# A change to a kernel

A Trainium2 kernel in Tile. Each change is traced through the code before it is run; then its result is given, and at the end why.

## The inputs

From the reference program:

~~~python
D_MODEL = 1024
BATCH = 1
SEQ = 256
DEPTH = 2
ROPE_THETA = 500000.0
NORM_EPS = 1e-6
Q_BLOCK = 128
MLA_HEADS = 8
MLA_NOPE_DIM = 64
MLA_ROPE_DIM = 32
MLA_QK_DIM = MLA_NOPE_DIM + MLA_ROPE_DIM
MLA_V_DIM = 64
MLA_Q_RANK = 384
MLA_KV_RANK = 256
CONV_CH = 512
CONV_WIDTH = 31
NSA_HEADS = 8
NSA_KV_GROUPS = 2
NSA_HEAD_DIM = 64
NSA_ROPE_DIM = NSA_HEAD_DIM // 4
NSA_N_BRANCH = 3
CMP_BLOCK = 32
CMP_STRIDE = 16
CMP_HIDDEN = 128
SLC_BLOCK = 64
SLC_TOP_N = 16
WINDOW = 512
NSA_Q_BLOCK = 64
FORCED_BLOCK_SCORE = 1e6
N_MIXERS = 3
D_FF = 4 * D_MODEL
IN_SPLITS = (
    MLA_Q_RANK,
    MLA_KV_RANK,
    MLA_ROPE_DIM,
    2 * CONV_CH,
    NSA_HEADS * NSA_HEAD_DIM,
    2 * NSA_N_BRANCH * NSA_KV_GROUPS * NSA_HEAD_DIM,
    NSA_N_BRANCH * NSA_HEADS,
    N_MIXERS * D_MODEL,
)
D_IN = sum(IN_SPLITS)
SPLIT_IDX = tuple(int(v) for v in np.cumsum(IN_SPLITS)[:-1])
kernel_name = "hybrid_mla_conformer_nsa_block"
~~~

The reference program's inputs, by name, type and shape:

~~~text
x: float32 [1, 256, 1024]
g_mix: float32 [2, 1024]
w_in: float32 [2, 1024, 6072]
g_cq: float32 [2, 384]
g_ckv: float32 [2, 256]
w_uq: float32 [2, 384, 768]
w_ukv: float32 [2, 256, 1024]
g_q_mla: float32 [2, 96]
g_k_mla: float32 [2, 96]
w_o_mla: float32 [2, 512, 1024]
b_glu: float32 [2, 1024]
w_dw: float32 [2, 31, 512]
b_dw: float32 [2, 512]
g_conv_ln: float32 [2, 512]
b_conv_ln: float32 [2, 512]
w_conv_out: float32 [2, 512, 1024]
b_conv_out: float32 [2, 1024]
pe_cmp_k: float32 [2, 32, 64]
pe_cmp_v: float32 [2, 32, 64]
w_cmp_k1: float32 [2, 2048, 128]
w_cmp_k2: float32 [2, 128, 64]
w_cmp_v1: float32 [2, 2048, 128]
w_cmp_v2: float32 [2, 128, 64]
g_q_nsa: float32 [2, 64]
g_k_nsa: float32 [2, 64]
w_o_nsa: float32 [2, 512, 1024]
w_out: float32 [2, 1024, 1024]
g_ffn: float32 [2, 1024]
w_ff1: float32 [2, 1024, 4096]
w_ff2: float32 [2, 4096, 1024]
~~~

## The kernel

This version passes the check below. Parts that the changes do not touch are left out, as marked.

~~~python
from contextlib import ExitStack
import numpy as np
import concourse.bass as bass
import concourse.tile as tile
from concourse import mybir
from concourse._compat import with_exitstack
F32 = mybir.dt.float32
R32 = mybir.dt.float32r
BF16 = mybir.dt.bfloat16
I32 = mybir.dt.int32
AF = mybir.ActivationFunctionType
ALU = mybir.AluOpType
AX = mybir.AxisListType
P = 128
D = 1024
T = 256
NB = T // P
DEPTH = 2
EPS = 1e-6
H = 8
QK = 96
RM = 32
RN = 16
DH = 64
# ... lines 25 to 31 stand in the diff
_o = 0
for _n, _w in _COLS:
    COL[_n] = (_o, _w)
    _o += _w
NCOL = _o
# ... lines 37 to 42 left out
NROW = _o
_CST = [("ident", 128), ("cmask", 128), ("cosm", 64), ("sinm", 64), ("cosn", 32), ("sinn", 32),
# ... lines 45 to 50 left out
NCST = _o
# ... lines 52 to 56 left out
def trunk_kernel(ctx: ExitStack, tc: tile.TileContext, A, out, depth=DEPTH, dbg=None):
    nc = tc.nc
    cp = ctx.enter_context(tc.tile_pool(name="cp", bufs=1))
    lp = ctx.enter_context(tc.tile_pool(name="lp", bufs=2))
    wp = ctx.enter_context(tc.tile_pool(name="wp", bufs=3))
    ap_ = ctx.enter_context(tc.tile_pool(name="ap", bufs=1))
# ... lines 63 to 69 stand in the diff
    PA = 6
    RB = 5
    S1 = 6
    WB = 5
    mm = nc.tensor.matmul
    act = nc.scalar.activation
# ... lines 76 to 94 stand in the diff
    nc.gpsimd.memset(onesm, 1.0 / 512)
    cosm = C("cosm").rearrange("p (b r) -> p b r", b=NB)
    sinm = C("sinm").rearrange("p (b r) -> p b r", b=NB)
    cosn = C("cosn").rearrange("p (b r) -> p b r", b=NB)
    sinn = C("sinn").rearrange("p (b r) -> p b r", b=NB)
    cmpm = C("cmpm").rearrange("p (b c) -> p b c", b=NB)
    def raw(src, n):
        r = wp.tile([P, 1024], F32, tag="raw", name="raw", bufs=RB)[:, :n]
        nc.sync.dma_start(out=r, in_=src)
        return r
    def piece(src, k, ring=0, half=0):
        n = src.shape[-1]
        r = raw(src, n)
        if ring == 0:
            hi = wp.tile([P, 1024], R32, tag="hi", name="hi", bufs=WB)[:, :n]
            lo = wp.tile([P, 1024], R32, tag="lo", name="lo", bufs=WB)[:, :n]
        else:
            if half == 0:
                ring2[0] = (ap_.tile([P, 2048], R32, tag="big", name="hi2", bufs=4),
                            ap_.tile([P, 2048], R32, tag="big", name="lo2", bufs=4))
            hi, lo = (t[:, half * 1024:half * 1024 + n] for t in ring2[0])
        act(hi, r, AF.Copy)
        tt(out=lo, in0=r, in1=hi.bitcast(F32), op=ALU.subtract)
# ... lines 118 to 125 left out
    def gemm_a(ps, ah, al, wh, wl, ks, first=True, last=True):
        n = len(ks)
        for i, (kw, ka) in enumerate(ks):
            mm(ps, lhsT=ah(ka), rhs=wh(kw), start=(first and i == 0), stop=False)
            mm(ps, lhsT=ah(ka), rhs=wl(kw), start=False, stop=False)
            mm(ps, lhsT=al(ka), rhs=wh(kw), start=False, stop=(last and i == n - 1))
    def split(hi, lo, src, tmp_shape=None):
        act(hi, src, AF.Copy)
        tt(out=lo, in0=src, in1=hi.bitcast(F32), op=ALU.subtract)
    def rsqrt(v, p, n, name):
        s = stat(n, name + "_s", I32)
        y = stat(n, name + "_y")
        h = stat(n, name + "_h")
        t = stat(n, name + "_t")
        s, y, h, t = s[:p], y[:p], h[:p], t[:p]
        ts(out=s, in0=v.bitcast(I32), scalar1=1, scalar2=None, op0=ALU.logical_shift_right)
        ts(out=h, in0=v, scalar1=-0.5, scalar2=None, op0=ALU.mult)
        ts(out=y.bitcast(I32), in0=s, scalar1=-1, scalar2=0x5f3759df, op0=ALU.mult, op1=ALU.add)
        for _ in range(3):
            if n == 1:
                ts(out=t, in0=y, scalar1=y, scalar2=h, op0=ALU.mult, op1=ALU.mult)
                ts(out=y, in0=t, scalar1=1.5, scalar2=y, op0=ALU.add, op1=ALU.mult)
            else:
                tt(out=t, in0=y, in1=y, op=ALU.mult)
# ... lines 150 to 171 stand in the diff
        for i in range(2):
            act(q, x[:, b, i * 512:(i + 1) * 512], AF.Square, accum_out=s[:, i:i + 1])
        v = stat(1, name + "_v")
        tt(out=v, in0=s[:, 0:1], in1=s[:, 1:2], op=ALU.add)
        ts(out=v, in0=v, scalar1=1.0 / D, scalar2=EPS, op0=ALU.mult, op1=ALU.add)
        return v
    def bc(ap, shape):
        return ap.broadcast_to(shape)
    def rope(X, n, half, ct, st, name, eng=None):
# ... lines 181 to 183 left out
        a = sp.tile([P, n, r], F32, tag="ra%d" % (n * r), name=name + "_ra", bufs=2)[:p]
        c = sp.tile([P, n, r], F32, tag="rb%d" % (n * r), name=name + "_rb", bufs=2)[:p]
        ctb = bc(ct.rearrange("p (o r) -> p o r", o=1), [p, n, r])
        stb = bc(st.rearrange("p (o r) -> p o r", o=1), [p, n, r])
        eng.tensor_tensor(out=a, in0=X[:, :, 0:r], in1=ctb, op=ALU.mult)
        eng.tensor_tensor(out=c[:, :, 0:half], in0=X[:, :, half:r], in1=stb[:, :, 0:half], op=ALU.mult)
        eng.tensor_tensor(out=c[:, :, half:r], in0=X[:, :, 0:half], in1=stb[:, :, half:r], op=ALU.mult)
        eng.tensor_tensor(out=X[:, :, 0:r], in0=a, in1=c, op=ALU.add)
# ... lines 192 to 200 stand in the diff
        def Rw(n):
            o, w = ROW[n]
            return rows[:, o:o + w]
        def s2(shape, name, dt=F32):
            return sp.tile(shape, dt, tag="s2", bufs=S2, name=name)
        def s1(name):
            return sp.tile([P, T], F32, tag="s1", bufs=S1, name=name)
        def pa(name, dt=F32):
            return sp.tile([P, 512], dt, tag="pa", bufs=PA, name=name)
# ... lines 210 to 215 stand in the diff
            for b in range(nb):
                nc.gpsimd.tensor_tensor(out=ct[:, b], in0=cs[:, b], in1=g, op=ALU.mult)
                nc.gpsimd.tensor_tensor(out=st[:, b], in0=sn[:, b], in1=gs, op=ALU.mult)
            return ct, st
        tq_m = table(cosm, sinm, Rw("qm"), Rw("qms"), NB, RM, "tqm")
        tk_m = table(cosm, sinm, Rw("km"), Rw("kms"), NB, RM, "tkm")
        tq_n = table(cosn, sinn, Rw("qn"), Rw("qns"), NB, RN, "tqn")
        tk_n = table(cosn, sinn, Rw("kn"), Rw("kns"), NB, RN, "tkn")
        tk_c = table(C("cosc").rearrange("p (b r) -> p b r", b=1), C("sinc").rearrange("p (b r) -> p b r", b=1),
                     Rw("kn"), Rw("kns"), 1, RN, "tkc")
        hv = lp.tile([P, 18], F32, tag="hv", name="hv", bufs=1)
# ... lines 227 to 237 stand in the diff
            for kp in range(4):
                wh, wl = piece(A["wA%d" % i][l, kp], 2)
                for b in range(NB):
                    gemm_a(ps[b][:, :n], hA(hh, b), hA(hl, b), lambda k: wh[:, k, :], lambda k: wl[:, k, :],
# ... lines 242 to 244 left out
        def take(n):
            ps = psum("mm", "psB")
            res = []
            for m in range(n):
                i = bpos[0]
                bpos[0] += 1
                wh, wl = piece(A["wB"][l, i], 8)
                o = ps[:, m * T:(m + 1) * T]
                gemm_b(o, lambda k: wh[:, k, :], lambda k: wl[:, k, :], hB(hh), hB(hl), [(k, k) for k in range(8)])
                res.append((B_TILES[i], o))
            return res, ps
        kr = ap_.tile([P, NB, 32], F32, tag="kr", name="kr")
        sg = ap_.tile([P, NB, 24], F32, tag="sg", name="sg")
        kcv = [s2([P, 4, 2, DH], "kcv") for _ in range(NB)]
# ... lines 259 to 263 left out
        ts(out=sg, in0=sg, scalar1=0.5, scalar2=0.5, op0=ALU.mult, op1=ALU.add)
        vsw = ap_.tile([P, NB, 2, P], F32, tag="vsw", name="vsw")
# ... lines 266 to 268 left out
        for b in range(NB):
            pv = psA[b].rearrange("p (z v d) -> p z v d", z=2, v=2)
# ... lines 271 to 284 left out
        ts(out=nv, in0=nst.rearrange("p b n -> p (b n)"), scalar1=1.0 / DH, scalar2=EPS, op0=ALU.mult, op1=ALU.add)
        nr = rsqrt(nv, P, 24, "nr").rearrange("p (b n) -> p b n", b=NB)
        qTn = ap_.tile([P, 4, T], F32, tag="qTn", name="qTn")
        kTn = ap_.tile([P, 2, T], F32, tag="kTn", name="kTn")
        for b in range(NB):
            tt(out=qn[b], in0=qn[b], in1=bc(col(nr[:, b, 0:8]), [P, 8, DH]), op=ALU.mult)
            tt(out=ksw[:, b], in0=ksw[:, b], in1=bc(col(nr[:, b, 8:12]), [P, 4, DH]), op=ALU.mult)
            rope(qn[b], 8, RN // 2, tq_n[0][:, b], tq_n[1][:, b], "rqn")
            rope(ksw[:, b], 4, RN // 2, tk_n[0][:, b], tk_n[1][:, b], "rkn")
            pt = psum("at", "qTn_p")
            for j in range(4):
                nc.tensor.transpose(pt[:, j * P:(j + 1) * P], qn[b][:, 2 * j:2 * j + 2].rearrange("p g d -> p (g d)"), ident)
            act(qTn[:, :, b * P:(b + 1) * P], pt.rearrange("p (j t) -> p j t", j=4), AF.Copy, scale=hv[:, 17:18])
            pt = psum("at", "kTn_p")
            for z in range(2):
                nc.tensor.transpose(pt[:, z * P:(z + 1) * P], ksw[:, b, 2 * z:2 * z + 2].rearrange("p g d -> p (g d)"), ident)
            ts(out=kTn[:, :, b * P:(b + 1) * P], in0=pt[:, :2 * P].rearrange("p (z t) -> p z t", z=2),
               scalar1=K("nk"), scalar2=None, op0=ALU.mult)
        kbd = ap_.tile([P, 32], F32, tag="kbd", name="kbd")
        vbd = ap_.tile([P, 2, DH], F32, tag="vbd", name="vbd")
        PcT = ap_.tile([P, T], F32, tag="PcT", name="PcT")
# ... lines 306 to 312 stand in the diff
                act(KD[0:64, :, b * P:(b + 1) * P], ptv[0:64], AF.Copy)
                if b == 0:
                    act(KD[64:128, :, 0:P - 1], ptv[64:128, :, 1:P], AF.Copy)
                else:
                    act(KD[64:128, :, b * P - 1:(b + 1) * P - 1], ptv[64:128], AF.Copy)
            nc.gpsimd.memset(kbd, 0.0)
            for xi, (wn, pe, w2) in enumerate((("ck1", "pek", "ck2"), ("cv1", "pev", "cv2"))):
                G = s2([P, 16, 2, 16], "G")
                nc.gpsimd.memset(G.rearrange("p a g c -> p (a g c)"), 0.0)
                for ph in range(2):
                    src = KD[:, 2 * xi:2 * xi + 2, 16 * ph:16 * ph + 240].rearrange("p g (c a u) -> p a g c u", a=8, u=2)
                    for g in range(2):
# ... lines 325 to 331 stand in the diff
                th = stat(32, "cmpt")
# ... lines 333 to 339 stand in the diff
                    kx = kx2[:, 0]
                    kq = sp.tile([P, DH], F32, tag="kq", name="kq", bufs=1)[:32]
                    cs = stat(1, "css")
                    act(kx, p2[:32, :DH], AF.Copy, scale=0.5)
                    act(kq, p2[:32, :DH], AF.Square, scale=0.5, accum_out=cs[:32])
                    cv_ = stat(1, "csv")
                    ts(out=cv_[:32], in0=cs[:32], scalar1=1.0 / DH, scalar2=EPS, op0=ALU.mult, op1=ALU.add)
                    cr = rsqrt(cv_[:32], 32, 1, "cr")
# ... lines 348 to 354 stand in the diff
                        ts(out=kbd[sl, 16 * g:16 * g + 16], in0=p3[sl, 16 * g:16 * g + 16], scalar1=K("nk")[sl],
                           scalar2=None, op0=ALU.mult)
                else:
                    s4 = stat(128, "cmps4")
                    nc.vector.tensor_copy(s4.rearrange("p (r c) -> p r c", r=4),
                                          bc(s.rearrange("p (o c) -> p o c", o=1), [P, 4, 32]))
                    mm(p2[:, :DH], lhsT=s4, rhs=K(w2), start=True, stop=True)
# ... lines 362 to 368 stand in the diff
                    mm(pS[:, o:o + 32], lhsT=qTn[:, j, b * P:(b + 1) * P], rhs=kbd, start=True, stop=True)
            Pc = sp.tile([P, NB, 8, 16], F32, tag="Pc", name="Pc", bufs=1)
            tt(out=Pc, in0=pS[:, :256].rearrange("p (b n c) -> p b n c", b=NB, c=16),
               in1=bc(cmpm.rearrange("p b (o c) -> p b o c", o=1), [P, NB, 8, 16]), op=ALU.add)
            Pcf = Pc.rearrange("p b n c -> p (b n) c")
            cmx = stat(16, "cmx")
            nc.vector.tensor_reduce(out=cmx, in_=Pcf, axis=AX.X, op=ALU.max)
            ts(out=cmx, in0=cmx, scalar1=NEG * 0.1, scalar2=None, op0=ALU.max)
            tt(out=Pcf, in0=Pcf, in1=bc(col(cmx), [P, 16, 16]), op=ALU.subtract)
            act(Pcf, Pcf, AF.Exp)
            csm = stat(16, "csm")
            nc.vector.tensor_reduce(out=csm, in_=Pcf, axis=AX.X, op=ALU.add)
            ts(out=csm, in0=csm, scalar1=1e-30, scalar2=None, op0=ALU.max)
            crc = stat(16, "crc")
            nc.vector.reciprocal(crc, csm)
            sgv = sg.rearrange("p b (g j n) -> p b j g n", g=2, n=3)
            for b in range(NB):
# ... lines 386 to 464 stand in the diff
            ch, cl = (lambda i: cq[:, i] if i < 3 else ckv[:, i - 3]), (lambda i: cq[:, 3 + i] if i < 3 else ckv[:, i - 1])
            sqs = []
            for n in (1, 2, 2):
                res, _ = take(n)
                for (nm, i), o in res:
                    g = K("gcq", i) if nm == "cq" else K("gckv", i)
                    idx = len(sqs)
                    act(ch(idx), o, AF.Copy, scale=g)
                    stt(out=cl(idx), in0=o, scalar=g, in1=ch(idx).bitcast(F32), op0=ALU.mult, op1=ALU.subtract)
                    sq = s1("csq")
# ... lines 475 to 481 stand in the diff
                        mm(pss[:, o + b:o + b + 1], lhsT=sqs[i][:, b * P:(b + 1) * P], rhs=ones[:, 0:1],
                           start=(i == i0), stop=(i == i1 - 1))
            ts(out=cms[:, 0:2], in0=pss[:, 0:2], scalar1=EPS / 384, scalar2=EPS * EPS, op0=ALU.mult, op1=ALU.add)
            ts(out=cms[:, 2:4], in0=pss[:, 2:4], scalar1=1.0 / 256, scalar2=EPS, op0=ALU.mult, op1=ALU.add)
            rkv = rsqrt(cms[:, 2:4], P, 2, "rkv")
            return ch, cl, cms, rkv
        cA = lambda f, b: (lambda k: f(k)[:, b * P:(b + 1) * P])
        def mla_prep(ch, cl, cms, rkv):
            krs = stat(2, "krs")
            krr = ap_.tile([P, NB, 32], F32, tag="krr", name="krr")
            for b in range(NB):
                kq2 = stat(32, "krq")
                act(kq2, kr[:, b, :], AF.Square, accum_out=krs[:, b:b + 1])
                nc.gpsimd.tensor_copy(krr[:, b, :], kr[:, b, :])
                rope(krr[:, b:b + 1, :], 1, RM // 2, tk_m[0][:, b], tk_m[1][:, b], "rkr", nc.gpsimd)
# ... lines 497 to 503 stand in the diff
                dv = dst[:QK, 4 * i:4 * i + 4, b * P:(b + 1) * P]
                if on_act:
                    act(dv, ptv[:QK], AF.Copy, scale=vec[:QK])
                else:
                    ts(out=dv, in0=ptv[:QK], scalar1=vec[:QK], scalar2=None, op0=ALU.mult)
            wq = [piece(A["uq"][l, k], 1) for k in range(3)]
            for b in range(NB):
                mst = stat(8, "mst")
                xq = []
                for i in range(2):
                    ps = psum("mm", "uq")
                    gemm_a(ps[:, :384], cA(ch, b), cA(cl, b), lambda k: wq[k][0][:, 0, 384 * i:384 * i + 384],
                           lambda k: wq[k][1][:, 0, 384 * i:384 * i + 384], [(k, k) for k in range(3)])
                    sq = s2([P, 4, QK], "msq")
                    act(sq.rearrange("p h d -> p (h d)"), ps[:, :384], AF.Square)
                    xq.append(s2([P, 4, QK], "xq"))
                    act(xq[i].rearrange("p h d -> p (h d)"), ps[:, :384], AF.Copy)
                    nc.vector.tensor_reduce(out=mst[:, 4 * i:4 * i + 4], in_=sq, axis=AX.X, op=ALU.add)
                mv = stat(8, "mv")
                ts(out=mv, in0=mst, scalar1=1.0 / QK, scalar2=cms[:, b:b + 1], op0=ALU.mult, op1=ALU.add)
# ... lines 524 to 529 left out
            for b in range(NB):
# ... lines 531 to 546 left out
                for i in range(2):
                    rk = col(mr[:, 4 * i:4 * i + 4])
                    xk = s2([P, 4, QK], "xk")
                    tt(out=xk[:, :, RM:], in0=kn[:, 4 * i:4 * i + 4], in1=bc(rk, [P, 4, DH]), op=ALU.mult)
                    tt(out=xk[:, :, :RM], in0=bc(krr[:, b:b + 1, :], [P, 4, RM]), in1=bc(rk, [P, 4, RM]), op=ALU.mult)
                    heads_T(xk, i, b, kTm, K("vk"), True)
        def glu():
            upad = sp.tile([P, 4, T + 30], F32, tag="cv", name="upad", bufs=2)
            nc.gpsimd.memset(upad[:, :, 0:30], 0.0)
            for i in range(4):
# ... lines 557 to 560 left out
                stt(out=upad[:, i, 30:], in0=g_, scalar=1.0, in1=a_, op0=ALU.add, op1=ALU.mult)
            return upad
        def taps(ca, upad, k0, k1):
            for k in range(k0, k1):
                for i in range(4):
                    if k == 0:
                        ts(out=ca[:, i], in0=upad[:, i, 0:T], scalar1=K("wdw", 31 * i), scalar2=K("bdw", i),
                           op0=ALU.mult, op1=ALU.add)
                    else:
# ... lines 570 to 590 stand in the diff
                mm(prb[:, b * P:(b + 1) * P], lhsT=ones, rhs=dg, start=True, stop=True)
            yh = ap_.tile([P, 8, T], R32, tag="big", name="yh", bufs=4)
            yl = ap_.tile([P, 8, T], R32, tag="big", name="yl", bufs=4)
            for i in range(4):
                tt(out=ca[:, i], in0=ca[:, i], in1=prb[:, :T], op=ALU.mult)
# ... lines 596 to 598 left out
                stt(out=ca[:, i], in0=ct, scalar=1.0, in1=ca[:, i], op0=ALU.add, op1=ALU.mult)
                split(yh[:, i], yl[:, i], ca[:, i])
            return yh, yl
        gt = {}
        def gates(n):
            for _ in range(n):
                i = B_TILES[bpos[0]][1]
                if i % 8 == 0:
                    gt[i // 8] = ap_.tile([P, 8, T], F32, tag="big", name="gt", bufs=4)
                res, ps = take(2)
                act(gt[i // 8][:, i % 8:i % 8 + 2], ps.rearrange("p (m t) -> p m t", m=2), AF.Tanh, scale=0.5)
        upad = glu()
        ca = sp.tile([P, 4, T], F32, tag="cv", name="ca", bufs=2)
        lr = low_rank()
        compress_kv()
        oh = ap_.tile([P, 8, T], R32, tag="hh", name="oh", bufs=2)
# ... lines 615 to 638 stand in the diff
                if gi != 1:
                    gsl = gt[gi][:, c:c + 2].rearrange("p c t -> p (c t)")
                else:
                    res, ps = take(2)
                    assert res[0][0][1] == 8 + c
                    gsl = s2([P, 512], "gb")
                    act(gsl, ps, AF.Tanh, scale=0.5)
                wh, wl = piece(A[wn][l, c2], 4)
                ps = psum("mm", "wo")
                for u in range(2):
                    gemm_b(ps[:, u * T:(u + 1) * T], lambda k: wh[:, k, u * P:(u + 1) * P],
                           lambda k: wl[:, k, u * P:(u + 1) * P], hB(th_), hB(tl_), [(k, k + ko) for k in range(4)])
# ... lines 651 to 670 stand in the diff
        for b in range(NB):
            acc_pass(po4, held, mh, ml, 8, b)
            for n in range(2):
                xs = x[:, b, n * 512:(n + 1) * 512]
                stt(out=xs, in0=po4[b][n], scalar=0.5, in1=xs, op0=ALU.mult, op1=ALU.add)
            transposed(x[:, b], b, K("gffn"), h2, l2, "n2t")
        r2 = []
        for b in range(NB):
            v = sumsq_row(b, "n2")
# ... lines 680 to 686 stand in the diff
            ps = psum("mm", "ff1")
            for u in range(2):
                wh, wl = piece(A["ff1"][l, 2 * gi + u], 8)
                gemm_b(ps[:, u * T:(u + 1) * T], lambda k: wh[:, k, :], lambda k: wl[:, k, :], hB(h2), hB(l2),
                       [(k, k) for k in range(8)])
            r = s2([P, 512], "r")
            act(r, ps, AF.Relu)
            rhf, rlf = pa("rh", R32), pa("rl", R32)
            act(rhf, r, AF.Square)
            stt(out=r, in0=ps, scalar=0.0, in1=r, op0=ALU.max, op1=ALU.mult)
            tt(out=rlf, in0=r, in1=rhf.bitcast(F32), op=ALU.subtract)
# ... lines 698 to 700 left out
        for gi in range(NG):
            if gi + 1 < NG:
                rs.append(ff1(gi + 1))
            held.append([(2 * gi + u, u) + piece(A["ff2"][l, 2 * gi + u], 1, ring=1, half=u) for u in range(2)])
            if gi < NG - tail:
# ... lines 706 to 717 left out
def _lay(w, k, n):
    L, K_, N_ = w.shape
    return np.ascontiguousarray(w.reshape(L, k, P, N_ // n, n).transpose(0, 3, 2, 1, 4)).reshape(L, N_ // n, P, k * n)
def _rowsplit(w, k):
    L, K_, N_ = w.shape
    return np.ascontiguousarray(w.reshape(L, K_ // (P * k), k, P, N_).transpose(0, 1, 3, 2, 4)).reshape(L, K_ // (P * k), P, k * N_)
def _consts():
    f = np.float32
    c = np.zeros((P, NCST), f)
    def put(n, a):
        o, w = CST[n]
        c[:, o:o + w] = np.asarray(a, f).reshape(P, w)
    put("ident", np.eye(P))
    i = np.arange(P)
    put("cmask", np.where(i[None, :] > i[:, None], f(NEG), f(0)))
    def rot(pos, rot_dim):
        half = rot_dim // 2
        inv = np.power(f(500000.0), -np.arange(half, dtype=f) * f(2.0 / rot_dim)).astype(f)
        ang = pos.astype(f)[..., None] * inv
        cs, sn = np.cos(ang).astype(f), np.sin(ang).astype(f)
        return np.concatenate([cs, cs], -1), np.concatenate([-sn, sn], -1)
    pos = i[:, None] + P * np.arange(NB)[None, :]
    a, b = rot(pos, 32)
    put("cosm", a)
    put("sinm", b)
    a, b = rot(pos, 16)
    put("cosn", a)
    put("sinn", b)
    a, b = rot((i % 16) * 16 + 31, 16)
    put("cosc", a)
    put("sinc", b)
    cc = np.arange(16)
    ok = ((cc * 16 + 31)[None, None, :] <= pos[:, :, None]) & (cc < NCMP)[None, None, :]
    put("cmpm", np.where(ok, f(0), f(NEG)))
    put("bdm", np.where(((i % 32) // 16)[:, None] == np.arange(2)[None, :], f(0.5), f(0)))
    return c
def _arrays(inp):
    f = {k: np.asarray(v) for k, v in inp.items()}
    L = DEPTH
    one = np.float32(1)
# ... lines 758 to 764 stand in the diff
    off = {"cq": o_cq, "ckv": o_ckv, "ua": o_u, "ug": o_u + 512, "gt": o_gm}
    wb = np.concatenate([w[:, :, off[n] + P * i:off[n] + P * (i + 1)] for n, i in B_TILES], -1)
    a["wB"] = _lay(wb, 8, P)
    a["uq"] = _rowsplit(f["w_uq"], 1)
    ukv = f["w_ukv"].reshape(L, 256, H, 2, DH).transpose(0, 1, 3, 2, 4).reshape(L, 256, 1024)
    a["ukv"] = _rowsplit(ukv, 1)
    a["ck1"], a["cv1"] = (_rowsplit(f[n], 8) for n in ("w_cmp_k1", "w_cmp_v1"))
    a["wo_mla"], a["wconv"] = (_lay(f[n], 4, 256) for n in ("w_o_mla", "w_conv_out"))
    won = f["w_o_nsa"].reshape(L, 2, 4, DH, D).transpose(0, 2, 1, 3, 4).reshape(L, 512, D)
    a["wo_nsa"] = _lay(np.ascontiguousarray(won), 4, 256)
    a["w_out"] = _rowsplit(f["w_out"], 1)
    a["ff1"] = _lay(f["w_ff1"], 8, 128)
    a["ff2"] = _rowsplit(f["w_ff2"], 1)
    cols = np.zeros((L, P, NCOL), np.float32)
    def put(n, v):
        o, wd = COL[n]
# ... lines 781 to 787 stand in the diff
    for n, src in (("vq", "g_q_mla"), ("vk", "g_k_mla")):
        v = np.ones((L, P), np.float32)
        v[:, RM:QK] = f[src][:, RM:]
        put(n, v[:, :, None])
    for n, src in (("nq", "g_q_nsa"), ("nk", "g_k_nsa")):
        v = np.ones((L, 2, DH), np.float32)
        v[:, :, RN:] = f[src][:, None, RN:]
        put(n, v.reshape(L, P, 1))
    for n, src in (("pek", "pe_cmp_k"), ("pev", "pe_cmp_v")):
        put(n, f[src].reshape(L, 16, P).transpose(0, 2, 1))
    put("ck2", f["w_cmp_k2"])
    put("cv2", f["w_cmp_v2"])
    a["cols"] = cols
    rows = np.zeros((L, NROW), np.float32)
    for n, src, r in (("qm", "g_q_mla", RM), ("km", "g_k_mla", RM), ("qn", "g_q_nsa", RN), ("kn", "g_k_nsa", RN)):
        g = f[src][:, :r]
        o, wd = ROW[n]
        rows[:, o:o + wd] = g
        o, wd = ROW[n + "s"]
        rows[:, o:o + wd] = np.concatenate([g[:, r // 2:], g[:, :r // 2]], -1)
# ... lines 808 to 823 left out
~~~

## The check

Each version is built for the chip and then run in the instruction-level simulator with its race detector on. The run must end, and the outputs must be finite and agree with the reference within bounds. A version can fail by a data race, a semaphore race, a deadlock, NaN or inf, wrong values, a read of memory that it has not written, or a refusal by the build. The simulator fills memory that was never written with NaN and refuses most reads of bytes that still belong to an earlier tile. Tile gives a tile its slot at its first write; tiles of one tag take their slots in the order in which the code first writes them, while other ready work may be reordered; a deadlock over slots is found when the kernel is built.

## Change 1, to the kernel above

~~~diff
--- before.py
+++ after.py
@@ -25,7 +25,7 @@
 FF = 4096
 NCMP = 15
 NEG = -1e30
-_COLS = [("gmix", 8), ("gffn", 8), ("gcq", 3), ("gckv", 2), ("bglu", 8), ("wdw", 124), ("bdw", 4),
+_COLS = [("gffn", 8), ("gcq", 3), ("gckv", 2), ("bglu", 8), ("wdw", 124), ("bdw", 4),
          ("gln", 4), ("bln", 4), ("bco", 8), ("vq", 1), ("vk", 1), ("nq", 1), ("nk", 1),
          ("pek", 16), ("pev", 16), ("ck2", 64), ("cv2", 64)]
 COL = {}
@@ -63,7 +63,7 @@
     sp = ctx.enter_context(tc.tile_pool(name="sp", bufs=2))
     pp = ctx.enter_context(tc.tile_pool(name="pp", bufs=1, space=bass.MemoryType.PSUM))
     def psum(tag, name):
-        return pp.tile([P, 512], F32, tag=tag, name=name, bufs={"mm": 2, "at": 4, "po": 1, "ch": 1}[tag])
+        return pp.tile([P, 512], F32, tag=tag, name=name, bufs={"mm": 2, "at": 3, "pt": 2, "po": 1}[tag])
     def stat(n, name, dt=F32):
         return sp.tile([P, n], dt, tag="st%d" % n, name=name, bufs=2 if n > 64 else 6)
     S2 = 6
@@ -76,19 +76,17 @@
     tt = nc.vector.tensor_tensor
     ts = nc.vector.tensor_scalar
     stt = nc.vector.scalar_tensor_tensor
+    cst = cp.tile([P, NCST], F32, name="cst")
+    ident = cst[:, 0:P]
     x = cp.tile([P, NB, D], F32, name="x")
-    for b in range(NB):
-        nc.sync.dma_start(out=x[:, b, :], in_=A["x"][b * P:(b + 1) * P, :])
-    cst = cp.tile([P, NCST], F32, name="cst")
-    nc.sync.dma_start(out=cst, in_=A["cst"])
+    nc.sync.dma_start(out=x[:, 0, :], in_=A["x"][0:P, :])
+    nc.sync.dma_start(out=ident, in_=A["ident"])
+    nc.sync.dma_start(out=x[:, 1, :], in_=A["x"][P:2 * P, :])
     def C(n):
         o, w = CST[n]
         return cst[:, o:o + w]
-    ident = C("ident")
     identb = cp.tile([P, P], BF16, name="identb")
     maskb = cp.tile([P, P], BF16, name="maskb")
-    nc.gpsimd.tensor_copy(identb, ident)
-    nc.gpsimd.tensor_copy(maskb, C("cmask"))
     ones = cp.tile([P, P], F32, name="ones")
     nc.gpsimd.memset(ones, 1.0)
     onesm = cp.tile([P, P], F32, name="onesm")
@@ -150,22 +148,27 @@
                 tt(out=t, in0=t, in1=h, op=ALU.mult)
                 stt(out=y, in0=t, scalar=1.5, in1=y, op0=ALU.add, op1=ALU.mult)
         return y
-    def transposed(src, b, g, hh, hl, name, r=None):
+    def transposed(src, b, g, hh, hl, name):
         for c0 in range(0, 8, 4):
             pt = psum("at", name)
-            sv = src[:, c0 * P:(c0 + 4) * P]
-            if r is not None:
-                xn = sp.tile([P, 512], F32, tag="s2", bufs=S2, name=name + "x")
-                ts(out=xn, in0=sv, scalar1=r, scalar2=None, op0=ALU.mult)
-                sv = xn
-            for c in range(4):
-                nc.tensor.transpose(pt[:, c * P:(c + 1) * P], sv[:, c * P:(c + 1) * P], ident)
+            for c in range(c0, c0 + 4):
+                nc.tensor.transpose(pt[:, (c - c0) * P:(c - c0 + 1) * P], src[:, c * P:(c + 1) * P], ident)
             for c in range(c0, c0 + 4):
                 pc = pt[:, (c - c0) * P:(c - c0 + 1) * P]
                 hc = hh[:, c, b * P:(b + 1) * P]
                 act(hc, pc, AF.Copy, scale=g[:, c:c + 1])
                 stt(out=hl[:, c, b * P:(b + 1) * P], in0=pc, scalar=g[:, c:c + 1], in1=hc.bitcast(F32),
                     op0=ALU.mult, op1=ALU.subtract)
+    def normed(src, b, r, grow, hh, hl, name):
+        for c0 in range(0, 8, 4):
+            sl = slice(c0 * P, (c0 + 4) * P)
+            xn = sp.tile([P, 512], F32, tag="s2", bufs=S2, name=name + "x")
+            stt(out=xn, in0=src[:, sl], scalar=r, in1=grow[:, sl], op0=ALU.mult, op1=ALU.mult)
+            pt = psum("at", name)
+            for c in range(4):
+                nc.tensor.transpose(pt[:, c * P:(c + 1) * P], xn[:, c * P:(c + 1) * P], ident)
+            split(hh[:, c0:c0 + 4, b * P:(b + 1) * P], hl[:, c0:c0 + 4, b * P:(b + 1) * P],
+                  pt.rearrange("p (c t) -> p c t", c=4))
     def sumsq_row(b, name):
         q = sp.tile([P, D // 2], F32, tag="s2", bufs=S2, name=name + "_q")
         s = stat(2, name + "_ss")
@@ -192,9 +195,7 @@
     def layer(l):
         last_layer = l == depth - 1
         cols = lp.tile([P, NCOL], F32, tag="cols", name="cols")
-        nc.sync.dma_start(out=cols, in_=A["cols"][l])
         rows = lp.tile([P, NROW], F32, tag="rows", name="rows", bufs=1)
-        nc.sync.dma_start(out=rows, in_=A["rows"][l])
         def K(n, i=None):
             o, w = COL[n]
             return cols[:, o:o + w] if i is None else cols[:, o + i:o + i + 1]
@@ -210,6 +211,18 @@
         hB = lambda t: (lambda k: t[:, k, :])
         hA = lambda t, b: (lambda k: t[:, k, b * P:(b + 1) * P])
         col = lambda ap: ap.rearrange("p (n o) -> p n o", o=1)
+        hh = ap_.tile([P, 8, T], R32, tag="hh", name="hh", bufs=2)
+        hl = ap_.tile([P, 8, T], R32, tag="hl", name="hl", bufs=2)
+        grow = raw(bass.AP(tensor=A["gmix"].tensor, offset=A["gmix"].offset + l * D, ap=[[0, P], [1, D]]), D)
+        for b in range(NB):
+            r = rsqrt(sumsq_row(b, "n1"), P, 1, "n1")
+            normed(x[:, b], b, r, grow, hh, hl, "n1t")
+        if l == 0:
+            nc.sync.dma_start(out=cst[:, P:], in_=A["cst"][:, P:])
+            nc.gpsimd.tensor_copy(identb, ident)
+            nc.gpsimd.tensor_copy(maskb, C("cmask"))
+        nc.sync.dma_start(out=cols, in_=A["cols"][l])
+        nc.sync.dma_start(out=rows, in_=A["rows"][l])
         def table(cs, sn, g, gs, nb, r, name):
             ct = lp.tile([P, nb, r], F32, tag=name + "c", name=name + "c", bufs=1)
             st = lp.tile([P, nb, r], F32, tag=name + "s", name=name + "s", bufs=1)
@@ -227,11 +240,6 @@
         for o, n, src, f in ((0, 8, "bglu", 0.5), (8, 4, "gln", 0.5), (12, 4, "bln", 0.5),
                              (16, 1, "vq", float(QK) ** -0.5), (17, 1, "nq", float(DH) ** -0.5)):
             nc.gpsimd.tensor_scalar(out=hv[:, o:o + n], in0=K(src), scalar1=f, scalar2=None, op0=ALU.mult)
-        hh = ap_.tile([P, 8, T], R32, tag="hh", name="hh", bufs=2)
-        hl = ap_.tile([P, 8, T], R32, tag="hl", name="hl", bufs=2)
-        for b in range(NB):
-            r = rsqrt(sumsq_row(b, "n1"), P, 1, "n1")
-            transposed(x[:, b], b, K("gmix"), hh, hl, "n1t", r)
         def part_a(i, name):
             n = A_COLS[i]
             ps = [psum("at", name) for _ in range(NB)]
@@ -306,7 +314,7 @@
         def compress_kv():
             KD = ap_.tile([P, 4, T], F32, tag="big", name="KD", bufs=4)
             for b in range(NB):
-                pt = psum("ch", "KD_p")
+                pt = psum("pt", "KD_p")
                 ptv = pt.rearrange("p (x t) -> p x t", x=4)
                 for xg in range(4):
                     nc.tensor.transpose(ptv[:, xg], kcv[b][:, xg].rearrange("p o d -> p (o d)"), ident)
@@ -325,7 +333,7 @@
                         tt(out=G[:, 8 * ph:8 * ph + 8, g, 0:NCMP], in0=src[:, :, g, :, 0],
                            in1=bc(col(K(pe)[:, 8 * ph:8 * ph + 8]), [P, 8, NCMP]), op=ALU.add)
                 w1 = [raw(A[wn][l, i], 1024).rearrange("p (k n) -> p k n", k=8) for i in range(2)]
-                ph_ = psum("ch", "cmp1")
+                ph_ = psum("pt", "cmp1")
                 for k in range(16):
                     mm(ph_[:, :32], lhsT=w1[k // 8][:, k % 8, :], rhs=G[:, k].rearrange("p g c -> p (g c)"),
                        start=(k == 0), stop=(k == 15))
@@ -333,7 +341,7 @@
                 act(th, ph_[:, :32], AF.Tanh, scale=0.5)
                 s = stat(32, "cmps")
                 stt(out=s, in0=th, scalar=1.0, in1=ph_[:, :32], op0=ALU.add, op1=ALU.mult)
-                p2 = psum("ch", "cmp2")
+                p2 = psum("pt", "cmp2")
                 if xi == 0:
                     mm(p2[:32, :DH], lhsT=s, rhs=K(w2), start=True, stop=True)
                     kx2 = sp.tile([P, 2, DH], F32, tag="kx", name="kx", bufs=1)[:32]
@@ -348,7 +356,7 @@
                     ts(out=kx, in0=kx, scalar1=cr, scalar2=None, op0=ALU.mult)
                     rope(kx.rearrange("p (o d) -> p o d", o=1), 1, RN // 2, tk_c[0][:32, 0], tk_c[1][:32, 0], "rkc")
                     nc.vector.tensor_copy(kx2[:, 1], kx)
-                    p3 = psum("ch", "cmp3")
+                    p3 = psum("pt", "cmp3")
                     nc.tensor.transpose(p3[:, :32], kx2.rearrange("p o d -> p (o d)"), ident[:32, :32])
                     for g in range(2):
                         sl = slice(64 * g, 64 * g + 64)
@@ -362,7 +370,7 @@
                     tt(out=vbd, in0=bc(p2[:, :DH].rearrange("p (o d) -> p o d", o=1), [P, 2, DH]),
                        in1=bc(col(C("bdm")), [P, 2, DH]), op=ALU.mult)
         def compress_scores():
-            pS = psum("ch", "cS")
+            pS = psum("pt", "cS")
             for b in range(NB):
                 for j in range(4):
                     o = b * 128 + j * 32
@@ -386,79 +394,93 @@
                 cv = crc[:, b * 8:(b + 1) * 8].rearrange("p (j g) -> p j g", j=4)
                 tt(out=cv, in0=cv, in1=sgv[:, b, :, :, 0], op=ALU.mult)
             tt(out=Pcf, in0=Pcf, in1=bc(col(crc), [P, 16, 16]), op=ALU.mult)
-            pt = psum("ch", "PcT_p")
+            pt = psum("pt", "PcT_p")
             for b in range(NB):
                 nc.tensor.transpose(pt[:, b * P:(b + 1) * P], Pc[:, b].rearrange("p n c -> p (n c)"), ident)
             act(PcT, pt[:, :T], AF.Copy)
         oh = ol = None
-        def softmax_unit(pS, b, nz, gate, name):
-            nk = P * (b + 1)
-            n = nz * nk
-            pv = pS[:, :n].rearrange("p (z k) -> p z k", z=nz)
-            nm = stat(nz, name + "m")
+        def softmax_unit(pS, n, gate, name):
+            pv = pS.rearrange("p (z k) -> p z k", z=n)
+            nm = stat(n, name + "m")
             nc.vector.tensor_reduce(out=nm, in_=pv, axis=AX.X, op=ALU.max, negate=True)
             Pt = pa(name + "P")
-            Pv = Pt[:, :n].rearrange("p (z k) -> p z k", z=nz)
-            sm = stat(nz, name + "s")
-            for z in range(nz):
+            Pv = Pt.rearrange("p (z k) -> p z k", z=n)
+            sm = stat(n, name + "s")
+            for z in range(n):
                 act(Pv[:, z], pv[:, z], AF.Exp, bias=nm[:, z:z + 1], accum_out=sm[:, z:z + 1])
-            rc = stat(nz, name + "r")
+            rc = stat(n, name + "r")
             nc.vector.reciprocal(rc, sm)
             if gate is not None:
-                tt(out=rc, in0=rc, in1=gate, op=ALU.mult)
-            for z in range(nz):
-                if z == 0:
+                rv = rc.rearrange("p (h z) -> p h z", z=2)
+                tt(out=rv, in0=rv, in1=gate, op=ALU.mult)
+            unit[0] += 1
+            if unit[0] % 2:
+                tt(out=Pv, in0=Pv, in1=bc(col(rc), [P, n, 512 // n]), op=ALU.mult)
+            else:
+                for z in range(n):
                     act(Pv[:, z], Pv[:, z], AF.Copy, scale=rc[:, z:z + 1])
-                else:
-                    ts(out=Pv[:, z], in0=Pv[:, z], scalar1=rc[:, z:z + 1], scalar2=None, op0=ALU.mult)
-            pt = psum("at", name + "T")
-            for i in range(nz * (b + 1)):
+            pt = psum("pt", name + "T")
+            for i in range(4):
                 nc.tensor.transpose(pt[:, i * P:(i + 1) * P], Pt[:, i * P:(i + 1) * P], ident)
             PT = pa(name + "PT")
-            act(PT[:, :n], pt[:, :n], AF.Copy)
+            act(PT, pt, AF.Copy)
             return PT
-        def nsa_attention(j, o):
+        unit = [0]
+        sgh = sg.rearrange("p b (h n) -> p b h n", n=3)
+        def nsa_attention(jp, o):
             po = psum("po", "nO")
-            for b in range(NB):
+            def compressed(j, b0, b1):
+                r = slice(32 * (2 * jp + j), 32 * (2 * jp + j) + 32)
+                mm(po[:, j * T + b0 * P:j * T + b1 * P], lhsT=vbd[r].rearrange("p g d -> p (g d)"),
+                   rhs=PcT[r, b0 * P:b1 * P], start=False, stop=(j == 1), tile_position=(r.start, 0))
+            for b, js in ((0, (0, 1)), (1, (0,)), (1, (1,))):
                 nk = P * (b + 1)
-                pSs = [psum("at", "nS") for g in range(2)]
-                pvs = [pS[:, :2 * nk].rearrange("p (z k) -> p z k", z=2) for pS in pSs]
+                nj = len(js)
+                PTs = []
                 for g in range(2):
                     gs = slice(64 * g, 64 * g + 64)
-                    mm(pvs[g], lhsT=qTn[gs, j, b * P:(b + 1) * P], rhs=kTn[gs, :, 0:nk], start=True, stop=False)
-                for g in range(2):
-                    mm(pvs[g][:, :, b * P:nk], lhsT=identb, rhs=bc(maskb.rearrange("p (o k) -> p o k", o=1), [P, 2, P]),
-                       start=False, stop=True)
-                PTs = [softmax_unit(pSs[g], b, 2, sg[:, b, 3 * (g * 4 + j) + 1:3 * (g * 4 + j) + 3], "n") for g in range(2)]
-                for z in range(2):
+                    pS = psum("at", "nS")
+                    pv = pS.rearrange("p (h z k) -> p h z k", h=nj, z=2)
+                    for i, j in enumerate(js):
+                        mm(pv[:, i], lhsT=qTn[gs, 2 * jp + j, b * P:(b + 1) * P], rhs=kTn[gs, :, 0:nk], start=True, stop=False)
+                        mm(pv[:, i, :, b * P:nk], lhsT=identb, rhs=bc(maskb.rearrange("p (o k) -> p o k", o=1), [P, 2, P]),
+                           start=False, stop=True)
+                    h0 = g * 4 + 2 * jp + js[0]
+                    PTs.append(softmax_unit(pS, 2 * nj, sgh[:, b, h0:h0 + nj, 1:3], "n"))
+                for i, j in enumerate(js):
+                    for z in range(2):
+                        for kb in range(b + 1):
+                            u = (i * 2 + z) * (b + 1) + kb
+                            for g in range(2):
+                                gs = slice(64 * g, 64 * g + 64)
+                                c = j * T + b * P
+                                mm(po[gs, c:c + P], lhsT=vsw[:, kb, z, gs], rhs=PTs[g][:, u * P:(u + 1) * P],
+                                   start=(b == 0 and u == 0), stop=False)
+                if js[-1] == 0 or b == 0:
+                    compressed(0, b, b + 1)
+            compressed(1, 0, 2)
+            split(o[0][:, 4 + 2 * jp:6 + 2 * jp], o[1][:, 4 + 2 * jp:6 + 2 * jp], po.rearrange("p (j t) -> p j t", j=2))
+        def mla_attention(jp, o):
+            po = psum("po", "mO")
+            for b, hs in ((0, (0, 1, 2, 3)), (1, (0, 1)), (1, (2, 3))):
+                nk = P * (b + 1)
+                pS = psum("at", "mS")
+                pv = pS.rearrange("p (h k) -> p h k", k=nk)
+                for i, hh_ in enumerate(hs):
+                    h = 4 * jp + hh_
+                    mm(pv[:, i], lhsT=qTm[:QK, h, b * P:(b + 1) * P], rhs=kTm[:QK, h, 0:nk], start=True, stop=False)
+                    mm(pv[:, i, b * P:nk], lhsT=identb, rhs=maskb, start=False, stop=True)
+                PT = softmax_unit(pS, len(hs), None, "m")
+                for i0 in range(0, len(hs), 2):
                     for kb in range(b + 1):
-                        i = z * (b + 1) + kb
-                        for g in range(2):
-                            gs = slice(64 * g, 64 * g + 64)
-                            mm(po[gs, b * P:(b + 1) * P], lhsT=vsw[:, kb, z, gs], rhs=PTs[g][:, i * P:(i + 1) * P],
-                               start=(b == 0 and i == 0), stop=False)
-            for b in range(NB):
-                mm(po[:, b * P:(b + 1) * P], lhsT=vbd[32 * j:32 * j + 32].rearrange("p g d -> p (g d)"),
-                   rhs=PcT[32 * j:32 * j + 32, b * P:(b + 1) * P], start=False, stop=(b == NB - 1), tile_position=(32 * j, 0))
-            split(o[0][:, 4 + j], o[1][:, 4 + j], po[:, :T])
-        def mla_attention(j, o):
-            po = psum("po", "mO")
-            for b in range(NB):
-                nk = P * (b + 1)
-                PTs = []
-                for g in range(2):
-                    h = 2 * j + g
-                    pS = psum("at", "mS")
-                    mm(pS[:, :nk], lhsT=qTm[:QK, h, b * P:(b + 1) * P], rhs=kTm[:QK, h, 0:nk], start=True, stop=False)
-                    mm(pS[:, b * P:nk], lhsT=identb, rhs=maskb, start=False, stop=True)
-                    PTs.append(softmax_unit(pS, b, 1, None, "m"))
-                for kb in range(b + 1):
-                    for g in range(2):
-                        h = 2 * j + g
-                        gs = slice(64 * g, 64 * g + 64)
-                        mm(po[gs, b * P:(b + 1) * P], lhsT=Vm[:, kb, h * DH:(h + 1) * DH], rhs=PTs[g][:, kb * P:(kb + 1) * P],
-                           start=(b == 0), stop=(b == 1 and kb == 1))
-            split(o[0][:, j], o[1][:, j], po[:, :T])
+                        for i in (i0, i0 + 1):
+                            h = 4 * jp + hs[i]
+                            gs = slice(64 * (h % 2), 64 * (h % 2) + 64)
+                            c = (hs[i] // 2) * T + b * P
+                            u = i * (b + 1) + kb
+                            mm(po[gs, c:c + P], lhsT=Vm[:, kb, h * DH:(h + 1) * DH], rhs=PT[:, u * P:(u + 1) * P],
+                               start=(b == 0 and i0 == 0), stop=(b == 1 and hs[i] >= 2 and kb == 1))
+            split(o[0][:, 2 * jp:2 * jp + 2], o[1][:, 2 * jp:2 * jp + 2], po.rearrange("p (j t) -> p j t", j=2))
         def low_rank():
             cq = ap_.tile([P, 8, T], R32, tag="big", name="cq", bufs=4)
             ckv = ap_.tile([P, 4, T], R32, tag="ckv", name="ckv")
@@ -475,7 +497,7 @@
                     act(sq, o, AF.Square)
                     sqs.append(sq)
             cms = sp.tile([P, 4], F32, tag="cms", name="cms", bufs=1)
-            pss = psum("ch", "css")
+            pss = psum("pt", "css")
             for i0, i1, o in ((0, 3, 0), (3, 5, 2)):
                 for b in range(NB):
                     for i in range(i0, i1):
@@ -497,7 +519,7 @@
             kse = stat(2, "kse")
             ts(out=kse, in0=krs, scalar1=1.0 / QK, scalar2=EPS, op0=ALU.mult, op1=ALU.add)
             def heads_T(xx, i, b, dst, vec, on_act):
-                pt = psum("ch", "mT")
+                pt = psum("pt", "mT")
                 ptv = pt.rearrange("p (h t) -> p h t", h=4)
                 for h in range(4):
                     nc.tensor.transpose(ptv[:QK, h], xx[:, h, :], ident)
@@ -570,21 +592,21 @@
                         stt(out=ca[:, i], in0=upad[:, i, k:k + T], scalar=K("wdw", 31 * i + k), in1=ca[:, i],
                             op0=ALU.mult, op1=ALU.add)
         def conv_norm(ca):
-            pm = psum("ch", "cmu")
+            pm = psum("pt", "cmu")
             for i in range(4):
                 mm(pm[:, :T], lhsT=onesm, rhs=ca[:, i], start=(i == 0), stop=(i == 3))
             csq = [s1("csq4") for _ in range(4)]
             for i in range(4):
                 tt(out=ca[:, i], in0=ca[:, i], in1=pm[:, :T], op=ALU.subtract)
                 act(csq[i], ca[:, i], AF.Square)
-            pvv = psum("ch", "cvar")
+            pvv = psum("pt", "cvar")
             for b in range(NB):
                 for i in range(4):
                     mm(pvv[:, b:b + 1], lhsT=csq[i][:, b * P:(b + 1) * P], rhs=onesm[:, 0:1], start=(i == 0), stop=(i == 3))
             cvv = stat(2, "cvv")
             ts(out=cvv, in0=pvv[:, 0:2], scalar1=EPS, scalar2=None, op0=ALU.add)
             crs = rsqrt(cvv, P, 2, "crs")
-            prb = psum("ch", "crb")
+            prb = psum("pt", "crb")
             for b in range(NB):
                 dg = sp.tile([P, P], F32, tag="dg", name="dg")
                 ts(out=dg, in0=ident, scalar1=crs[:, b:b + 1], scalar2=None, op0=ALU.mult)
@@ -615,24 +637,21 @@
         ol = ap_.tile([P, 8, T], R32, tag="hl", name="ol", bufs=2)
         compress_scores()
         nsa_attention(0, (oh, ol))
-        gates(2)
-        nsa_attention(1, (oh, ol))
-        gates(2)
+        gates(4)
         Vm = ap_.tile([P, NB, 512], F32, tag="Vm", name="Vm")
         qTm = ap_.tile([P, H, T], F32, tag="big", name="qTm", bufs=4)
         kTm = ap_.tile([P, H, T], F32, tag="big", name="kTm", bufs=4)
         mla_prep(*lr)
-        nsa_attention(2, (oh, ol))
-        nsa_attention(3, (oh, ol))
+        nsa_attention(1, (oh, ol))
         taps(ca, upad, 0, 15)
-        for j in range(4):
+        for j in range(2):
             mla_attention(j, (oh, ol))
         gates(4)
         taps(ca, upad, 15, 31)
         yh, yl = conv_norm(ca)
         mh = ap_.tile([P, 8, T], R32, tag="hh", name="mh", bufs=2)
         ml = ap_.tile([P, 8, T], R32, tag="hl", name="ml", bufs=2)
-        for wn, th_, tl_, ko, gi in (("wo_nsa", oh, ol, 4, 2), ("wo_mla", oh, ol, 0, 0), ("wconv", yh, yl, 0, 1)):
+        for wn, th_, tl_, ko, gi in (("wo_nsa", oh, ol, 4, 2), ("wconv", yh, yl, 0, 1), ("wo_mla", oh, ol, 0, 0)):
             for c2 in range(4):
                 c = 2 * c2
                 g2 = gt[2][:, c:c + 2].rearrange("p c t -> p (c t)")
@@ -651,20 +670,20 @@
                 if gi != 1:
                     stt(out=gsl, in0=gsl, scalar=1.0, in1=ps, op0=ALU.add, op1=ALU.mult)
                     if gi == 0:
-                        tt(out=g2, in0=g2, in1=gsl, op=ALU.add)
+                        tt(out=gsl, in0=g2, in1=gsl, op=ALU.add)
+                        split(mh[:, c:c + 2].rearrange("p c t -> p (c t)"), ml[:, c:c + 2].rearrange("p c t -> p (c t)"), gsl)
                 else:
                     ob = s2([P, 512], "ob")
                     for u in range(2):
                         act(ob[:, u * T:(u + 1) * T], ps[:, u * T:(u + 1) * T], AF.Identity, bias=K("bco", c + u))
                     stt(out=gsl, in0=gsl, scalar=1.0, in1=ob, op0=ALU.add, op1=ALU.mult)
-                    tt(out=gsl, in0=g2, in1=gsl, op=ALU.add)
-                    split(mh[:, c:c + 2].rearrange("p c t -> p (c t)"), ml[:, c:c + 2].rearrange("p c t -> p (c t)"), gsl)
+                    tt(out=g2, in0=g2, in1=gsl, op=ALU.add)
         def acc_pass(po4, held, ah, al, nk, b):
             for kw, ka, wh, wl in held:
                 for n in range(2):
                     gemm_a(po4[b][n], hA(ah, b), hA(al, b), lambda k: wh[:, 0, n * 512:(n + 1) * 512],
                            lambda k: wl[:, 0, n * 512:(n + 1) * 512], [(0, ka)], first=(kw == 0), last=(kw == nk - 1))
-        po4 = [[psum("at", "wo0"), psum("at", "wo1")], [psum("po", "wo2"), psum("ch", "wo3")]]
+        po4 = [[psum("at", "wo0"), psum("at", "wo1")], [psum("po", "wo2"), psum("pt", "wo3")]]
         held = [(k, k) + piece(A["w_out"][l, k], 1, ring=k // 4, half=k % 2) for k in range(8)]
         h2 = ap_.tile([P, 8, T], R32, tag="hh", name="h2", bufs=2)
         l2 = ap_.tile([P, 8, T], R32, tag="hl", name="l2", bufs=2)
@@ -680,7 +699,7 @@
             rv = stat(1, "rv")
             nc.vector.reciprocal(rv, v)
             r2.append(rv)
-        po4 = [[psum("at", "f0"), psum("at", "f1")], [psum("po", "f2"), psum("ch", "f3")]]
+        po4 = [[psum("at", "f0"), psum("at", "f1")], [psum("po", "f2"), psum("pt", "f3")]]
         NG = 16
         tail = 2
         def ff1(gi):
@@ -758,7 +777,7 @@
     w = f["w_in"]
     o_cq, o_ckv, o_kr, o_u, o_q, o_kv, o_g, o_gm = 0, 384, 640, 672, 1696, 2208, 2976, 3000
     kv = w[:, :, o_kv:o_kv + 768].reshape(L, D, 6, 128)
-    a = {"x": f["x"].reshape(T, D), "cst": _consts()}
+    a = {"x": f["x"].reshape(T, D), "cst": _consts(), "gmix": f["g_mix"], "ident": np.eye(P, dtype=np.float32)}
     w0 = np.concatenate([w[:, :, o_kr:o_kr + 32], w[:, :, o_g:o_g + 24], kv[:, :, 0], kv[:, :, 1]], -1)
     w1 = np.concatenate([kv[:, :, j] for j in (2, 3, 4, 5)], -1)
     a["wA0"], a["wA1"], a["wA2"] = (_rowsplit(v, 2) for v in (w0, w1, w[:, :, o_q:o_q + 512]))
@@ -781,7 +800,7 @@
         cols[:, :, o:o + wd] = v
     def per(v):
         return v.reshape(L, -1, P).transpose(0, 2, 1)
-    for n, src in (("gmix", "g_mix"), ("gffn", "g_ffn"), ("gcq", "g_cq"), ("gckv", "g_ckv"), ("bglu", "b_glu"),
+    for n, src in (("gffn", "g_ffn"), ("gcq", "g_cq"), ("gckv", "g_ckv"), ("bglu", "b_glu"),
                    ("bdw", "b_dw"), ("gln", "g_conv_ln"), ("bln", "b_conv_ln"), ("bco", "b_conv_out")):
         put(n, per(f[src]))
     put("wdw", f["w_dw"].reshape(L, 31, 4, P).transpose(0, 3, 2, 1).reshape(L, P, 124))
~~~

### Trace

1. The hunks, in order.
- `_COLS` and `_arrays` drop `gmix`; the host adds `A["gmix"]` and `A["ident"]`.
- PSUM tags become mm 2, at 3, pt 2, po 1; every `"ch"` becomes `"pt"`.
- `cst` loads in two parts: `ident` first, `cst[:, P:]` inside layer 0; the `identb`/`maskb` copies move there.
- `transposed` loses `r`; new `normed` (tags s2, at); `hh`/`hl`, `grow` (tag raw) and the norm move ahead of the `cols`/`rows` loads.
- `softmax_unit` covers all 512 columns, transposes into tag pt, uses `stat(4)` or `stat(2)`.
- `nsa_attention` and `mla_attention` handle head pairs and fill 512 columns of `po`.
- The calls become two per kind; `gates(4)` replaces two `gates(2)`; the output order becomes nsa, conv, mla.

2. PSUM space: 2+3+2+1 = 8 banks, the full eight. SBUF growth is only the st4 tag.

3. First reads. `normed` reads `ident`, written by `dma_start(out=ident, in_=A["ident"])`, an eye matrix. The remaining constants load before `table` and `tensor_copy(maskb, C("cmask"))`; `cosm` and its kin are views only. `sumsq_row`, `rsqrt` and `normed` use no `K` or `Rw`, and `cols`/`rows` load before `table` and `hv`. The two `cst` DMAs cover disjoint columns.

4. `grow`: the source `[[0, P], [1, D]]` at offset `l * D` repeats 1024 values on 128 partitions. The Trainium skill, "DMA: Bandwidth & Descriptors", allows a source to repeat. The `stt` gives x·r·g with g along the feature axis, equal to the old per-partition gain after the transpose. Its PSUM-free inputs start at partition 0. `split` reads `pt` as the single PSUM input; shapes are [P,4,128] on all sides. One raw slot of five is held until the norm ends, and the norm needs no weight.

5. Can tag at stall with three slots? `part_a` holds 2; `po4` holds 2. In attention `pS` is released after the Exp, and the transposes now sit in pt. At the layer boundary f0 and f1 are released by the residual add, which `normed` already follows through `x`.

6. Tag pt, two slots. `po4` holds one while ff1 uses mm, and `transposed` uses at. `compress_kv`: KD_p, cmp1, cmp2, cmp3 worked with one slot before. `conv_norm` is written after all attention; pm, pvv, prb each release after vector reads that need no later pt tile. Softmax `pt` tiles release after `act(PT, pt, AF.Copy)`, which needs a pa slot: at most Pt, PT, Pt, PT of the current trip plus two of the previous, within PA = 6, and the previous pair is freed by matmuls needing nothing later.

7. NSA scores, b=0, js=(0,1): `pv` is [h=2, z=2, k=128]. i=0: `start=True` on 0:256, mask adds there. i=1: `start=True` on 256:512 clears the bank's bits. Does that hurt i=0? The Trainium skill, "PSUM — Partial Sum Buffer", states that the flag clears bits and leaves data, and that matmuls complete in program order; i=0 is finished. For b=1: h=1, z=2, k=256, mask on k 128:256. All 512 columns are written before the softmax reads them. Gate: `h0 = g*4 + 2*jp + js[0]`, shape [P,nj,2], equal to `rv`; for jp=1, g=1, b=0 heads 6:8, in range.

8. NSA `po`. b=0: u = 0,1 (j=0, columns 0:128), u = 2,3 (j=1, columns 256:384). u=0 starts for g=0 on quadrants 0-1 and for g=1 on quadrants 2-3, so the whole bank is cleared once. u=1 adds, u=2 overwrites on clear bits, u=3 adds. `compressed(0,0,1)` adds on 0:128. b=1, js=(0,): u = z*2+kb = 0..3 on 128:256, first overwrites; `compressed(0,1,2)` follows since `js[-1] == 0`. b=1, js=(1,): i=0, columns 384:512, no compressed call. `compressed(1,0,2)` adds on 256:512 with `stop`. Each region receives the compressed term once. Rows r are 32·(2jp+j), the old head index.

9. New hazard: compressed matmuls from different row tiles into one bank. The same page warns that two TensorE writes from different row tiles of one tiling mode into one bank and quadrant collide; queue order does not separate them. For jp=0, `compressed(0,·)` uses rows 0:32 and `compressed(1,·)` rows 32:64, both into `po`, all four quadrants. The old code used one such row tile per `po`. Between `compressed(0,1,2)` and `compressed(1,0,2)` in program order stand the third trip's score matmuls, transposes and eight full-row PV matmuls into `po`. Those need the array rows of the earlier tile, and the last PV matmuls write 384:512, which `compressed(1,0,2)` also writes. The third trip's PV matmuls share the `po` bank with `compressed(0,1,2)`, so they stay after it. The two row tiles are never neighbours: `if js[-1] == 0 or b == 0` places them apart.

10. Score matmuls: g=0 (rows 0:64) and g=1 (rows 64:128) get separate `pS` tiles; both i in one `pS` share `gs`. The score matmuls use one row tile per bank.

11. MLA. b=0: four heads at k=128, each start then mask, sequential. PV with i0=0: i=0 starts on partitions 0:64, i=1 on 64:128, columns 0:128; i0=2 overwrites 256:384. b=1, hs=(0,1): u = i*2+kb, columns 128:256, kb=0 overwrites, kb=1 adds. hs=(2,3): 384:512, stop on kb=1 for both halves. Chunk 2jp + hs//2 equals h//2, half h%2, as in the old layout. `rearrange(k=nk)` gives 4×128 or 2×256.

12. Stat rings: nm, sm, rc take three of six slots per unit. In st2, `cms` has its own tag; `rkv` is an st2 tile from `low_rank`, held until `mla_prep`. It pins its slot while `nsa_attention(0)` takes twelve st2 tiles; the old code took twelve per call at the same place, and slots come from the free ones, five remaining for three per unit. Alternate scaling by `tt` or `act` multiplies by the same `rc`.

13. Tag big, four slots. The count of `gates` calls before `mla_prep` is unchanged: cq, gt, qTm, kTm. Later: second gt after cq, yh and yl after qTm and kTm. In the new order yh/yl are freed before gt[0]; both gt tiles live to the end of the loop, and the `w_out` ring tiles then find slots. `mh` takes the slot of `hh`; its first write now falls in the mla pass, after the conv pass's `take` calls, the last readers of `hh`. B_TILES is left out; only gi=1 calls `take`, once per c in both orders.

14. Sum: g2 = gated nsa; g2 += gated conv; gsl = g2 + gated mla, then `split`. Same three terms; `g2` is defined before use each trip.

15. No fault follows from the printed lines. The riskiest new access is the pair of row tiles writing one `po` bank, closed by `if js[-1] == 0 or b == 0: compressed(0, b, b + 1)`; next is the single start per bank, closed by `start=(b == 0 and u == 0)`. The residual risk is a race report on that bank or a simulator check on accumulation groups. The version should pass.

Verdict before the run: it passes the check (chance of passing: 77 in 100).

### Result

The version passed the check.

## Why change 1 passed

A near version failed with a data race:

~~~text
PsumBankConflict: PSUM bank conflict (core 0): PE WRITE(nO_1148) and the earlier PE WRITE(nO_1148) both use PSUM bank 7, partitions 0-31, and nothing orders them: the earlier instruction is PE instruction #889 and engine PE is only synchronized with PE instructions through #877. PSUM collision: two Tensor Engine matmuls from different row tiles (stationary operands at SBUF partitions 0 and 32, tiling mode 32x128) write the same PSUM bank quadrant (partitions 0-127 and 0-127) without ordering. The PE array runs different row tiles of one tiling mode concurrently; on trn2 this is NRT error 1004 (PSUM_COLLISION) at 4 or more fp32 columns per matmul and silently wrong sums at 1-2 columns.
[cut]
~~~

From that version to this one:

~~~diff
--- before.py
+++ after.py
@@ -430,4 +430,8 @@
         def nsa_attention(jp, o):
             po = psum("po", "nO")
+            def compressed(j, b0, b1):
+                r = slice(32 * (2 * jp + j), 32 * (2 * jp + j) + 32)
+                mm(po[:, j * T + b0 * P:j * T + b1 * P], lhsT=vbd[r].rearrange("p g d -> p (g d)"),
+                   rhs=PcT[r, b0 * P:b1 * P], start=False, stop=(j == 1), tile_position=(r.start, 0))
             for b, js in ((0, (0, 1)), (1, (0,)), (1, (1,))):
                 nk = P * (b + 1)
@@ -453,8 +457,7 @@
                                 mm(po[gs, c:c + P], lhsT=vsw[:, kb, z, gs], rhs=PTs[g][:, u * P:(u + 1) * P],
                                    start=(b == 0 and u == 0), stop=False)
-            for j in range(2):
-                r = slice(32 * (2 * jp + j), 32 * (2 * jp + j) + 32)
-                mm(po[:, j * T:(j + 1) * T], lhsT=vbd[r].rearrange("p g d -> p (g d)"), rhs=PcT[r, :],
-                   start=False, stop=(j == 1), tile_position=(r.start, 0))
+                if js[-1] == 0 or b == 0:
+                    compressed(0, b, b + 1)
+            compressed(1, 0, 2)
             split(o[0][:, 4 + 2 * jp:6 + 2 * jp], o[1][:, 4 + 2 * jp:6 + 2 * jp], po.rearrange("p (j t) -> p j t", j=2))
         def mla_attention(jp, o):
~~~

The bank at risk is `po` ("nO"), which now holds two head pairs, each with a compressed term from its own 32-row tile. The Trainium skill, "PSUM — Partial Sum Buffer", states that different row tiles may not write one bank at once and that software must order them; the message agrees.

The near version issued both terms back to back in `for j in range(2)`. For jp=0 the slices `r` start at 0 and 32, the stationary partitions in the message, and both write partitions 0-127 of `nO_1148`. Disjoint columns (0:256, 256:512) did not help. The kernel before the change had one such row tile per `po`, `tile_position=(32 * j, 0)`.

Here `if js[-1] == 0 or b == 0: compressed(0, b, b + 1)` issues the j=0 term after trips one and two, and `compressed(1, 0, 2)` comes after trip three. Between them stand 2×2×2 = 8 full-row PV matmuls into `po`. The run does not print what orders the pair; likely it is the wait of those matmuls on `act(PT, pt, AF.Copy)`, which follows later TensorE transposes. On a chip: not run.

The sums hold because `start=(b == 0 and u == 0)` clears the bits once per partition half, and each 128-column region is first overwritten, then added to.

The trace in hindsight. Step 9 decided it: it named the row-tile pair and the separating line, which the near run confirms as the live hazard. Its mechanism, "need the array rows of the earlier tile", was a guess; the message speaks of PE synchronisation and tiling mode.

Step 13 is false in "count of `gates` calls before `mla_prep` is unchanged": two `gates(2)` became one `gates(4)`; the four iterations are what is unchanged.

Steps 5 and 13 rested on left-out lines (the last residual add, `B_TILES`), step 12 on a guess about slot choice. The pass settles those, and step 15's doubts about the bank and the accumulation groups, for the build and simulator only.

To carry over. When a change packs matmuls with different `tile_position` rows into one PSUM tile, list what stands between them in TensorE order and what waits there; disjoint columns of one bank do not separate row tiles.
